# A change to a kernel

A Trainium2 kernel in Tile. Each change is traced through the code before it is run; then its result is given, and at the end why.

## The inputs

From the reference program:

~~~python
D_MODEL = 2048
BATCH = 1
SEQ = 256
DEPTH = 2
DEC_BATCH = 8
DEC_SEQ = 4
PAST_LEN = 2048
PAGE_SIZE = 128
N_META = 16
CONV_K = 4
CHUNK = 64
MIX_W = D_MODEL
GROUP_W = MIX_W // 4
N_HEADS_GRP = 4
HEAD_V = GROUP_W // N_HEADS_GRP
DN_DK = HEAD_V
GLA_DK = HEAD_V // 2
RET_DK = HEAD_V // 2
GLA_RANK = 16
GLA_TAU = 16
LRU_BLOCKS = N_HEADS_GRP
LRU_C = 8
ROPE_BASE = 10000.0
EPS = 1e-6
DN_QKV_W = 3 * N_HEADS_GRP * DN_DK
IN_SIZES = (DN_QKV_W, N_HEADS_GRP, N_HEADS_GRP, GROUP_W,
            N_HEADS_GRP * GLA_DK, N_HEADS_GRP * GLA_DK, GROUP_W, GLA_RANK,
            N_HEADS_GRP * RET_DK, N_HEADS_GRP * RET_DK, GROUP_W, MIX_W)
IN_W = sum(IN_SIZES)
kernel_name = 'hymba_delta_lru_gla_retention_step'
~~~

The reference program's inputs, by name, type and shape:

~~~text
x_prompt: float32 [1, 256, 2048]
x_sample: float32 [8, 4, 2048]
state_delta: float32 [2, 8, 4, 128, 128]
state_delta_conv: float32 [2, 8, 3, 1536]
state_lru: float32 [2, 8, 512]
state_lru_conv: float32 [2, 8, 3, 512]
state_gla: float32 [2, 8, 4, 64, 128]
state_ret: float32 [2, 8, 4, 64, 128]
meta_tokens: float32 [16, 2048]
norm_w: float32 [2, 2048]
w_in: float32 [2, 2048, 6168]
conv_a: float32 [2, 4, 1536]
a_log: float32 [2, 4]
dt_bias: float32 [2, 4]
norm_a: float32 [2, 128]
conv_b: float32 [2, 4, 512]
conv_b_bias: float32 [2, 512]
lru_wa: float32 [2, 4, 128, 128]
lru_ba: float32 [2, 512]
lru_wx: float32 [2, 4, 128, 128]
lru_bx: float32 [2, 512]
lru_lambda: float32 [2, 512]
gla_w2: float32 [2, 16, 256]
gla_b2: float32 [2, 256]
norm_c: float32 [2, 128]
w_out: float32 [2, 2048, 2048]
final_norm: float32 [2048]
~~~

## The kernel

This version passes the check below. Parts that the changes do not touch are left out, as marked.

~~~python
import math
from contextlib import ExitStack
import numpy as np
import concourse.bass as bass
import concourse.tile as tile
from concourse import mybir
from concourse._compat import with_exitstack
F32 = mybir.dt.float32
F32R = mybir.dt.float32r
U8 = mybir.dt.uint8
AF = mybir.ActivationFunctionType
ALU = mybir.AluOpType
PSUM = bass.MemoryType.PSUM
DRAM = bass.MemoryType.DRAM
L = 2
T = 304
TP = 272
KT = 16
NM = 16
NIN = 49
CH = [(0, 128), (128, 128), (256, 48)]
LEVELS = [64, 32, 16, 8, 4, 2, 1]
LN = {64: 256, 32: 256, 16: 256, 8: 272, 4: 272, 2: 304, 1: 304}
MLEV = [16, 8, 4, 2, 1]
def tile_order():
    o = [("small", 0)]
    def mat(m):
        for p in range(2):
            o.extend([(m + "q", p), (m + "k", p), (m + "v", 2 * p), (m + "v", 2 * p + 1)])
# ... lines 30 to 38 left out
KU = 4
HB = 4
RB = 4
NH = KT // KU
NW = 18
NN = 18
NS9 = 5
KEEP = 6
LATE = 19
RETIRE = 32
BACKLOG = 2
QUEUE = 2.5
MARGIN = 0.25
SLACK = 0.4
SLICED = ("levm", "cst", "par", "bufs", "cvo", "o", "xs")
BIG = ("xh", "xl", "xf")
FT = 4
SPARE = 6
GATES = [4, 5, 6, 7, 0, 1, 8, 9, 10, 11, 12, 13, 14, 15, 2, 3]
ORDER = tile_order()
def columns(kind, i):
    if kind == "conv":
        return (128 * i if i < 12 else 1544 + 128 * (i - 12)), 128
    base = {"gq": 2056, "gk": 2312, "gv": 2568, "rq": 3096, "rk": 3352, "rv": 3608, "gate": 4120}[kind]
    return base + 128 * i, 128
PC = {}
# ... lines 65 to 71 left out
NPAR = _n + 16
CC = {}
# ... lines 74 to 78 left out
NCST = _n
def seq_of(c, j):
    if c < 2:
        return 0, j
    return (0, j) if j < 16 else (1 + (j - 16) // 4, (j - 16) % 4)
def slot(u, j):
    if j < 16:
        return 32 * (j // 4) + 16 * u + 8 + j % 4
    b, t = (j - 16) // 4, (j - 16) % 4
    return 32 * (b % 4) + 16 * u + 4 * (b // 4) + t
def constants():
    f = np.float32
    c = np.zeros((128, NCST), f)
    def put(name, a):
        c[:, CC[name]:CC[name] + a.shape[1]] = a
    put("id", np.eye(128, dtype=f))
    mask = np.full((128, T), -1e30, f)
    diag = np.zeros((128, T), f)
    lev = np.zeros((128, len(MLEV), T), f)
    lg = np.log(f(1.0) - f(2.0) ** (f(-5.0) - np.arange(4, dtype=f))).astype(f)
    D = np.zeros((128, 4, T), f)
    FS = np.zeros((128, 2, T), f)
    TS = np.zeros((128, 3, 4), f)
# ... lines 102 to 139 left out
        for dst, src, n in ((0, 0, 4), (32, 4, 4), (64, 8, 16)):
# ... lines 141 to 144 left out
    pos = np.concatenate([np.arange(TP), np.tile(2048 + np.arange(4), 8)]).astype(f)
# ... lines 146 to 149 left out
    ret = np.stack([np.concatenate([rot, FS[:, p], D[:, 2 * p], D[:, 2 * p + 1]], 1) for p in range(2)])
# ... lines 151 to 160 left out
class Clocks:
    def __init__(self):
        self.t = dict.fromkeys("PAVGSD", 0.0)
        self.wrote, self.read, self.slot = {}, {}, {}
        self.ready = 0.0
        self.last = ""
    @property
    def pe(self):
        return self.t["P"]
    def key(self, ap):
        n = ap.tensor.name
        n = self.slot.get(n, n)
        if n.split("_")[0] in BIG:
            return n, ap.offset % (KT * T) // T
        return (n, ap.offset) if n.split("_")[0] in SLICED else n
    def seen(self, table, k, kind="-"):
        end, by = table.get(k, (0.0, kind))
        return end if by == kind else end + 0.1
    def free(self, ap):
        k = self.key(ap)
        return max(self.seen(self.wrote, k), self.seen(self.read, k))
    def settled(self, ap):
        return self.seen(self.wrote, self.key(ap)) + SLACK <= self.pe
    def op(self, kind, cost, outs, ins):
# ... lines 185 to 204 left out
        self.ready = max(self.ready, end + MARGIN)
def size(ap):
    n = 1
    for s in ap.shape[1:]:
        n *= s
    return n
def price(kind, name, n, ap, cols):
    if kind == "P":
        rate = 0.0009 if name == "transpose" else 0.00167 if cols is None else 0.000425
# ... lines 214 to 227 left out
class Engine:
    def __init__(self, real, kind, clocks):
        self.real, self.kind, self.clocks = real, kind, clocks
    def __getattr__(self, name):
        f = getattr(self.real, name)
        def call(*a, **k):
            r = f(*a, **k)
            aps = [x for x in a if hasattr(x, "tensor")]
            out = k["out"] if "out" in k else aps.pop(0)
            ins = aps + [v for q, v in k.items() if q != "out" and hasattr(v, "tensor")]
            cols = None if self.kind == "P" else sum(size(x) == 1 for x in ins)
            if self.kind == "P" and ins[0].dtype == F32R:
                cols = 1
            self.clocks.op(self.kind, price(self.kind, name, size(out), out, cols), [out], ins)
            return r
        return call
class Threads:
    def __init__(self, clocks):
        self.live, self.clocks = [], clocks
    def add(self, g, first=False):
        t = [g, self.clocks.ready]
        self.live.insert(0, t) if first else self.live.append(t)
    def poll(self, slack=BACKLOG):
        c = self.clocks
        for t in list(self.live):
            if t[1] > c.pe or max(c.t["A"], c.t["V"]) > c.pe + slack or c.t["S"] > c.pe + QUEUE:
                continue
            c.ready = 0.0
            try:
                next(t[0])
                t[1] = c.ready
            except StopIteration:
                self.live.remove(t)
    def idle(self):
        self.clocks.t["P"] += 0.2
        self.poll()
@with_exitstack
def trunk(ctx: ExitStack, tc: tile.TileContext, I, O):
    nc = tc.nc
    clk = Clocks()
    pe, act, dve, pool, sp = (Engine(e, k, clk) for e, k in ((nc.tensor, "P"), (nc.scalar, "A"), (nc.vector, "V"),
                                                             (nc.gpsimd, "G"), (nc.sync, "S")))
    mul, add, sub = ALU.mult, ALU.add, ALU.subtract
    table = [None]
    SETS = {AF.Exp: ("natural_log_exp_and_others",), AF.Ln: ("natural_log_exp_and_others",),
            AF.Silu: ("silu_and_others",), AF.Sigmoid: ("sigmoid_and_others",),
            AF.Tanh: ("sigmoid_and_others", "silu_and_others")}
    def tables(func):
        want = SETS.get(func)
        if want and table[0] not in want:
            nc.scalar.preload_act_table_set(want[0])
            clk.t["A"] += 1.3
            table[0] = want[0]
    def activ(out, in_, func, **kw):
        tables(func)
        act.activation(out, in_, func, **kw)
    def fetch(out, in_):
        sp.dma_start(out=out, in_=in_)
    def store(out, in_):
        r = clk.ready
        sp.dma_start(out=out, in_=in_)
        clk.ready = r
    def settled(*bs):
        while not all(clk.settled(b) for b in bs):
            yield
    one = ctx.enter_context(tc.tile_pool(name="one", bufs=1))
    wp = ctx.enter_context(tc.tile_pool(name="wp", bufs=3))
    two = ctx.enter_context(tc.tile_pool(name="two", bufs=2))
    pm = ctx.enter_context(tc.tile_pool(name="pm", bufs=2, space=PSUM))
    pb = ctx.enter_context(tc.tile_pool(name="pb", bufs=3, space=PSUM))
    dr = ctx.enter_context(tc.tile_pool(name="dr", bufs=1, space=DRAM))
    ctx.enter_context(tc.manual_schedule())
    cst = one.tile([128, NCST], F32, name="cst")
    par = one.tile([128, NPAR], F32, name="par")
    levm = one.tile([128, len(MLEV), T], U8, name="levm")
    ones = one.tile([128, 128], F32, name="ones")
    eps = one.tile([128, 4], F32, name="eps")
    def C(name, a=0, n=1):
        return cst[:, CC[name] + a:CC[name] + a + n]
    def PA(name, l, a=0, n=1):
        k = PC[name, l] if (name, l) in PC else PC[name]
        return par[:, k + a:k + a + n]
    ident = C("id", 0, 128)
    xh = one.tile([128, KT, T], F32R, name="xh", tag="xh")
    xl = one.tile([128, KT, T], F32R, name="xl")
    rstd = one.tile([128, T], F32, name="rstd")
    ssq = one.tile([128, T], F32, name="ssq")
    bufs = one.tile([128, 16, 24], F32, name="bufs")
    cvo = one.tile([128, 16, 27], F32, name="cvo")
    lst = one.tile([128, L, 4, 8], F32, name="lst")
    lso = one.tile([128, 4, 9], F32, name="lso")
    w2 = one.tile([128, L, 256], F32, name="w2")
    col = one.tile([128, 4, 3, 4], F32, name="col")
    rowt = one.tile([128, T], F32, name="rowt")
    coef = one.tile([128, 1], F32, name="coef")
    nlam = one.tile([128, 8], F32, name="nlam")
    glP = [one.tile([128, T], F32, name=f"glP{p}") for p in range(2)]
    zpad = [one.tile([128, 384], F32, name=f"z{i}") for i in range(2)]
    lx = {k: one.tile([128, 384], F32, name=f"lx{k}") for k in "de"}
    ktb = one.tile([112, 128], F32, name="ktb")
    vtb = one.tile([112, 128], F32, name="vtb")
    els = one.tile([128, 12], F32, name="els")
    tsb = one.tile([128, 4], F32, name="tsb")
    o_dram = dr.tile([128, KT, T], F32, name="o_dram")
    xs_dram = dr.tile([128, KT, T], F32, name="xs_dram")
    scr_rows = [dr.tile([8, T], F32, name=f"rows{l}") for l in range(L)]
    def place(i, dtype):
        return one.tile([128, T], dtype, name=f"m{i}", tag=f"m{i}")
# ... lines 336 to 338 left out
    wides = [[0.0, one.tile([128, 384], F32, name=f"g{i}")] for i in range(NW)]
    narrows = [[0.0, one.tile([128, T], F32, name=f"n{i}")] for i in range(NN)]
    spare, lent = [], {}
    S9s = [[0.0, one.tile([128, 9, 128], F32, name=f"s9_{i}")] for i in range(NS9)]
    at = {"e": 0}
    def lend(old):
        spare.clear()
        lent.clear()
        for i in range(2 * KT):
            b = place(i, F32)
            lent[id(b)] = i // 2
            spare.append([max([clk.pe] + [clk.free(t) for t in old]), b])
    def ripe(q):
        return [x for x in q if x[0] <= clk.pe]
    def choose(wide):
        w = ripe(wides)
        if wide:
            return wides, w
        m = [x for x in ripe(spare) if lent[id(x[1])] >= at["e"] - RETIRE]
        n = ripe(narrows)
        if m and (at["e"] < LATE or not n):
            return spare, sorted(m, key=lambda x: -lent[id(x[1])])
        return (narrows, n) if n else (wides, w if len(w) > KEEP else [])
    def take(n=1, wide=False):
        r = []
        while len(r) < n:
            q, c = choose(wide)
            if c:
                q.remove(c[0])
                r.append(c[0][1])
            else:
                yield
        return r if n > 1 else r[0]
    def take_now(wide=False):
        for _ in range(600):
            q, c = choose(wide)
            if c:
                q.remove(c[0])
                return c[0][1]
            bg.idle()
        raise RuntimeError("no buffer")
    def give(*bs):
        for b in bs:
            q = spare if id(b) in lent else wides if b.shape[1] == 384 else narrows
            q.append([clk.free(b), b])
    def claim(kt):
        i = GATES.index(kt)
        bs = [x for x in ripe(spare) if lent[id(x[1])] == i]
        if len(bs) < 2:
            return False
        for x in bs:
            spare.remove(x)
        mh[kt], ml[kt] = place(2 * i, F32R), place(2 * i + 1, F32R)
        return True
    def take9():
        while not ripe(S9s):
            yield
        x = min(ripe(S9s), key=lambda x: x[0])
        S9s.remove(x)
        return x[1]
    def give9(*bs):
        S9s.extend([clk.free(b), b] for b in bs)
    turn = {}
    def spin(t, tag, n):
        turn[tag] = (turn.get(tag, -1) + 1) % n
        clk.slot[t.tensor.name] = f"{tag}{turn[tag]}"
        return t
    def pt(tag):
        return spin(pb.tile([128, 512], F32, tag=tag, name=tag), tag, 3)
    def pmain():
        return spin(pm.tile([128, 512], F32, tag="main", name="main"), "main", 2)
    units = []
    for l in range(L):
        for ph, n in (("in", NIN), ("out", KT)):
            units += [(l, ph, e, q) for e in range(n) for q in range(NH) if ph == "out" or e or q == 0]
    units[:FT * NH + 1] = [(0, "in", e, q) for q in range(NH) for e in range(1, FT + 1)] + units[:1]
    raws, his, los = {}, {}, {}
    def load(u):
        if u >= len(units):
            return
        l, ph, e, q = units[u]
        raws[u] = spin(wp.tile([128, KU, 128], F32, tag="raw", name="raw", bufs=RB), "raw", RB)
        if ph == "in" and e == 0:
            store(raws[u], I["w_small"][l])
        else:
            store(raws[u], (I["w_in"][l, e - 1] if ph == "in" else I["w_out"][l, e])[:, KU * q:KU * q + KU, :])
    def split(u):
        if u >= len(units):
            return
        r = raws.pop(u)
        if units[u][1] == "in" and units[u][2] == 0:
            his[u] = los[u] = r
            return
        his[u] = spin(wp.tile([128, KU, 128], F32R, tag="hi", name="hi", bufs=HB), "hi", HB)
        los[u] = spin(wp.tile([128, KU, 128], F32R, tag="lo", name="lo", bufs=HB), "lo", HB)
        activ(his[u], r, AF.Copy)
        dve.tensor_sub(los[u], r, his[u].bitcast(F32))
    bg = Threads(clk)
    got = {}
    def need(*keys):
        while not all(k in got and (not hasattr(got[k], "tensor") or clk.settled(got[k])) for k in keys):
            yield
    def x_piece(l, kt, x):
        x_split(l, kt, x)
        squares(kt, x)
    def x_split(l, kt, x):
        nw = PA("nw", l, kt)
        activ(xh[:, kt, :], x, AF.Copy, scale=nw)
        dve.scalar_tensor_tensor(xl[:, kt, :], x, nw, xh[:, kt, :].bitcast(F32), op0=mul, op1=sub)
    def squares(kt, x, sq=None, last=False):
        a = ssq[:, T - x.shape[-1]:]
        if kt == 0:
            activ(a, x, AF.Square)
        else:
            if sq is None:
                sq = spin(two.tile([128, T], F32, tag="sq", name="sq"), "sq", 2)
            sq = sq[:, T - x.shape[-1]:]
            activ(sq, x, AF.Square)
            if last:
                return sq
            pool.tensor_add(a, a, sq)
    def finish_rstd(c0=0, more=None):
        ps = pt("e")
        r = rstd[:, c0:]
        pe.matmul(ps[:, c0:T], ones, ssq[:, c0:], start=True, stop=more is None)
        if more is not None:
            pe.matmul(ps[:, c0:T], ones, more, start=False, stop=True)
        activ(r, ps[:, c0:T], AF.Ln, scale=1.0 / 2048, bias=eps[:, 0:1])
        activ(r, r, AF.Exp, scale=-0.5)
    def seqs(t):
        return t[:, 275:331].rearrange("p (b s) -> p b s", s=7)
    def fours(t):
        return t[:, TP:T].rearrange("p (b s) -> p b s", s=4)
    def evac_conv(l, i, ps):
        ct = spin(two.tile([128, 332], F32, tag="ct", name="ct", bufs=3), "ct", 3)
        out = take_now()
        sv = seqs(ct)
        pool.memset(ct[:, 0:3], 0.0)
        pool.tensor_copy(out=sv[:, :, 0:3], in_=bufs[:, i, :].rearrange("p (b s) -> p b s", s=3))
        dve.tensor_mul(ct[:, 3:275], ps[:, 0:TP], rstd[:, 0:TP])
        dve.tensor_mul(sv[:, :, 3:7], fours(ps), fours(rstd))
        pool.tensor_copy(out=cvo[:, i, 0:3], in_=ct[:, 272:275])
        pool.tensor_copy(out=cvo[:, i, 3:27].rearrange("p (b s) -> p b s", s=3), in_=sv[:, :, 4:7])
        bg.add(conv_taps(l, i, ct, out), first=True)
    def conv_taps(l, i, ct, out):
        yield
        sv = seqs(ct)
        acc = spin(two.tile([128, 332], F32, tag="acc", name="acc"), "acc", 2)
# ... lines 487 to 499 left out
    def evac_plain(key, ps, scale=None, c0=0):
        t = take_now(key[0] in ("gk", "rk"))
        if scale is None:
            dve.tensor_mul(t[:, c0:T], ps[:, c0:T], rstd[:, c0:])
        else:
            dve.scalar_tensor_tensor(t[:, :T], ps[:, :T], scale, rstd, op0=mul, op1=mul)
        got[key] = t
    def rows_thread(l):
# ... lines 508 to 516 left out
        R = slice(0, 64)
# ... lines 518 to 529 left out
        dve.tensor_scalar(a[R, :T], a[R, :T], coef[R, 0:1], None, op0=mul)
        dve.tensor_tensor_scan(rowt[0:4, :], C("rm", 0, T)[0:4], a[0:4, :T], 0.0, op0=mul, op1=add)
        yield
        v = fours(rowt[0:4])
        dve.tensor_sub(b[0:4, 0:32].rearrange("p (b s) -> p b s", s=4),
                       v[:, :, 3:4].to_broadcast([4, 8, 4]), v)
        activ(rowt[32:36, :], a[32:36, :T], AF.Copy)
        for c0, n in ((0, 128), (128, 128), (256, 16)):
            activ(rowt[64:68, c0:c0 + n], rowt[0:4, c0:c0 + n], AF.Identity, scale=-1.0,
                  bias=rowt[0:4, c0 + n - 1:c0 + n])
        yield
        activ(rowt[64:68, TP:T], b[0:4, 0:32], AF.Copy)
        yield
        store(scr_rows[l][0:4, :], rowt[0:4, :])
        store(scr_rows[l][4:8, :], rowt[32:36, :])
        yield
        ps = pt("e")
        for c, (c0, n) in enumerate(CH):
            pe.transpose(ps[:n, 128 * c:128 * c + 96], rowt[0:96, c0:c0 + n], ident[0:96, 0:96])
        for c, (c0, n) in enumerate(CH):
            q = lambda k: ps[:n, 128 * c + 32 * k:128 * c + 32 * k + 4]
# ... lines 551 to 577 left out
    def stash(l, kt, o):
        if at["e"] > RETIRE and len(ripe(narrows)) >= SPARE:
            got["o", l, kt] = o
        else:
            store(o_dram[:, kt, :], o[:, :T])
            give(o)
            got["o", l, kt] = None
    def spots(x, u, rows, src):
        x = x[rows].rearrange("p (j g w) -> p j g w", j=3, g=4)
        src = src[rows, 256:304].rearrange("p (j g t) -> p j g t", j=3, g=4)
        for j, c in ((0, 8), (1, 0), (2, 4)):
            pool.tensor_copy(out=x[:, j, :, 16 * u + c:16 * u + c + 4], in_=src[:, j])
    def reads(tag, x, S9):
        ps = pt(tag)
        for j in (1, 2, 0):
            for g in range(4):
                pe.matmul(ps[32 * g:32 * g + 32, 0:128], x[:, 128 * j + 32 * g:128 * j + 32 * g + 32],
                          S9[:, 4 * j - 3 + g if j else 0, :], start=j == 1, stop=j == 0)
        return ps[:, 0:128]
    def state_update(tag, lhsT, vm, S9):
        k = lhsT.shape[0]
        for p0, n in ((0, 4), (4, 4), (8, 1)):
            ps = pt(tag)
            pe.matmul(ps[:, :128 * n], lhsT, vm[:k, p0:p0 + n, :], start=True, stop=True)
            dve.tensor_add(S9[:, p0:p0 + n, :], S9[:, p0:p0 + n, :],
                           ps[:, :128 * n].rearrange("p (b v) -> p b v", v=128))
            yield
    def spread(vm, v, rows):
        pool.tensor_mul(vm[:rows], v[:rows, None, :].to_broadcast([rows, 9, 128]),
                        C("m9", 0, 9)[:rows, :, None].to_broadcast([rows, 9, 128]))
    def o_norm(tag, l, kt, ot, sq, wcol, scale, bias, lnscale):
        ps = pt(tag)
        pe.matmul(ps[:, :T], ones, sq[:, :T], start=True, stop=True)
        activ(sq[:, :T], ps[:, :T], AF.Ln, scale=scale, bias=bias)
        activ(sq[:, :T], sq[:, :T], AF.Exp, scale=-0.5, bias=lnscale)
        yield
        if wcol is None:
            dve.tensor_mul(ot[:, :T], ot[:, :T], sq[:, :T])
        else:
            dve.scalar_tensor_tensor(ot[:, :T], ot[:, :T], wcol, sq[:, :T], op0=mul, op1=mul)
        yield from settled(ot)
        stash(l, kt, ot)
    LNC = math.log(128.0 ** -0.5)
    def delta_thread(l, p, tag):
        hs = (2 * p, 2 * p + 1)
        yield from need(("rows", l))
        dk = dr.tile([2, 128, 320], F32, tag="dk", name="dk", bufs=4)
        dx = dr.tile([20, 1024], F32, tag="dx", name="dx", bufs=4)
        K, Q, V, KN, VB, KTL, Eb, AT, qe, egl = ({} for _ in range(10))
        yield from need(*[("conv", l, k + h) for h in hs for k in (0, 4, 8)])
        GB = yield from take(2)
        BB = yield from take(2, True)
        yield from settled(scr_rows[l])
        for h in range(2):
            fetch(GB[h][:, :T], scr_rows[l][hs[h]:hs[h] + 1, :].to_broadcast([128, T]))
            fetch(BB[h][:, :T], scr_rows[l][4 + hs[h]:5 + hs[h], :].to_broadcast([128, T]))
            for d, k in ((K, 4), (Q, 0), (V, 8)):
                d[h] = got.pop(("conv", l, k + hs[h]))
                activ(d[h][:, :T], d[h][:, :T], AF.Silu)
            yield
        KN = dict(enumerate((yield from take(2, True))))
# ... lines 639 to 646 left out
            activ(s[h][:, :T], s[h][:, :T], AF.Exp, scale=-0.5)
            pool.memset(KN[h][:, T:384], 0.0)
            yield
        for h in range(2):
            dve.tensor_mul(KN[h][:, :T], K[h][:, :T], s[h][:, :T])
            give(K[h], s[h])
            qe[h] = yield from take()
            activ(qe[h][:, :T], GB[h][:, :T], AF.Exp)
            activ(BB[h][:, :T], BB[h][:, :T], AF.Exp)
            pool.tensor_add(GB[h][:, :T], GB[h][:, :T], C("mask", 0, T))
            yield
        for h in range(2):
            for src, d, k in ((V, VB, 1), (KN, KTL, 3)):
                d[h] = yield from take(1, True)
                ps = pt(tag)
                for c, (c0, n) in enumerate(CH):
                    pe.transpose(ps[:n, 128 * c:128 * c + 128], src[h][:, c0:c0 + n], ident)
                for c, (c0, n) in enumerate(CH):
                    activ(d[h][:n, 128 * c:128 * c + 128], ps[:n, 128 * c:128 * c + 128], AF.Copy,
                          scale=col[:n, k, c, hs[h]:hs[h] + 1])
                if src is V:
                    give(V[h])
                yield
            egl[h] = one.tile([128, 11], F32, tag=f"egl{p}{h}", name="egl")
# ... lines 671 to 674 left out
            for c, (c0, n) in enumerate(CH):
                activ(e[:, c0:c0 + n], GB[h][:, c0:c0 + n], AF.Exp, bias=col[:, 0, c, hs[h]:hs[h] + 1])
            give(GB[h])
            yield
            pool.tensor_mul(BB[h][:, :T], BB[h][:, :T], e[:, :T])
            pool.memset(BB[h][:, T:320], 0.0)
            AT[h] = e
            yield
        BM = BB
        for h in range(2):
            ps1, ps2 = pt(tag), pt(tag)
            for c, (c0, n) in enumerate(CH):
                k = KN[h][:, 128 * c:128 * c + 128]
                pe.matmul(ps1[:, c0:c0 + n], k, KN[h][:, c0:c0 + n], start=True, stop=True)
                pe.matmul(ps2[:, c0:c0 + n], k, Q[h][:, c0:c0 + n], start=True, stop=True)
            dve.tensor_mul(BM[h][:, :T], ps1[:, :T], BM[h][:, :T])
            dve.tensor_mul(AT[h][:, :T], ps2[:, :T], AT[h][:, :T])
            activ(Q[h][:, :T], Q[h][:, :T], AF.Square)
            yield from settled(BM[h])
            store(dk[h], BM[h][:, :320])
        yield from settled(dk[0], dk[1])
        yield
        big = []
        for _ in range(3):
            big.append((yield from take9()))
        fl = [t.rearrange("p a b -> p (a b)") for t in big]
        bk = fl[0][0:80, :1024].rearrange("p (j i) -> p j i", i=32)
        xk = fl[1][0:80, :256].rearrange("p (m i) -> p m i", i=32)
        tk = fl[2][0:80, :256]
        for h in range(2):
            for c in range(3):
                na = 4 if c < 2 else 2
                src = dk[h]
                ap = bass.AP(tensor=src.tensor, offset=src.offset + 128 * c,
                             ap=[[32 * 320 + 32, na], [320, 32], [1, 32]])
                p0 = 10 * h + 4 * c
                sp.dma_start(out=bk[p0:p0 + na], in_=ap)
            clk.ready = 0.0
            yield
        sp.dma_start(out=fl[1][0:80, :256], in_=I["xid"])
        yield
        for r in range(1, 4):
            sp.dma_start(out=fl[0][20 * r:20 * r + 20, :1024], in_=fl[0][0:20, :1024])
        yield
        for j in range(31):
            n, m = 31 - j, j // 4 + 1
            tv = tk[:, :n * m].rearrange("p (m i) -> p m i", m=m)
            pool.tensor_mul(tv, bk[:, j:j + 1, j + 1:32].to_broadcast([80, m, n]),
                            xk[:, 0:m, j:j + 1].to_broadcast([80, m, n]))
            pool.tensor_sub(xk[:, 0:m, j + 1:32], xk[:, 0:m, j + 1:32], tv)
            if j % 3 == 2:
                yield
        yield from settled(fl[1])
        src = dx[0:20]
        for r in range(4):
            store(bass.AP(tensor=src.tensor, offset=src.offset + 32 * r, ap=[[1024, 20], [128, 8], [1, 32]]),
                  xk[20 * r:20 * r + 20])
        give9(*big)
        XB = yield from take(1, True)
        yield from settled(dx)
        xb = XB[:, :192].rearrange("p (h c i) -> p h c i", h=2, c=3)
        xt = XB[:, 192:384].rearrange("p (h c i) -> p h c i", h=2, c=3)
        pool.memset(XB[64:128, 0:192], 0.0)
        for h in range(2):
            src = dx[10 * h:10 * h + 10]
            sp.dma_start(out=xb[:, h, 0:2, :], in_=bass.AP(tensor=src.tensor, offset=src.offset,
                                                          ap=[[32, 128], [4096, 2], [1, 32]]))
            sp.dma_start(out=xb[0:64, h, 2, :], in_=bass.AP(tensor=src.tensor, offset=src.offset + 8192,
                                                            ap=[[32, 64], [1, 32]]))
        UF = dict(enumerate((yield from take(2, True))))
        MS = yield from take(1, True)
        X6 = yield from take()
        x6 = X6[:, :256].rearrange("p (h c i) -> p h c i", h=2, c=2)
        for h in range(2):
            pool.memset(UF[h], 0.0)
        pool.memset(X6[0:64, 0:256], 0.0)
        uf = {h: UF[h].rearrange("p (c i) -> p c i", c=3) for h in range(2)}
        yield
        dve.transpose(out=XB[:, 192:384], in_=XB[:, 0:192])
        for h in range(2):
            for a in range(4):
                nch = 3 if a < 2 else 2
                pool.tensor_copy(out=uf[h][32 * a:32 * a + 32, 0:nch, 32 * a:32 * a + 32],
                                 in_=xb[32 * a:32 * a + 32, h, 0:nch, :])
        yield
        activ(x6[0:32, :, :, 0:32], xt[0:32, :, 0:2, :], AF.Copy)
        activ(x6[32:64, :, :, 32:64], xt[32:64, :, 0:2, :], AF.Copy)
        bm = lambda h, a, b, c, n: BM[h][a:a + n, 128 * c + b:128 * c + b + n]
        ms = MS[:, :128].rearrange("p (h c i) -> p h c i", h=2, c=2)
        ms2 = MS[:, 128:384].rearrange("p (h c i) -> p h c i", h=2, c=2)
# ... lines 765 to 789 left out
        activ(ms2[64:128], va[64:128], AF.Copy)
        give(*BM)
        yield
        pa = pt(tag)
# ... lines 794 to 796 left out
        for h in range(2):
            activ(uf[h][0:64, 0:2, 64:128], va[0:64, h], AF.Copy, scale=-1.0)
        give(MS, XB, X6)
        VN, SS, S9 = {}, {}, {}
        for h in range(2):
            VN[h] = yield from take(1, True)
            SS[h] = yield from take()
            S9[h] = yield from take9()
            store(S9[h][:, 1:9, :], I["s_delta"][l, hs[h]])
        yield
        ch = lambda t, c, n=128: t[:n, 128 * c:128 * c + 128]
        ps = pt(tag)
# ... lines 809 to 838 left out
        LQ, SL = {}, {}
# ... lines 840 to 857 left out
        VM = {}
# ... lines 859 to 866 left out
        for h in range(2):
# ... lines 868 to 882 left out
            yield
            yield from o_norm(tag, l, hs[h], sel, lq, PA("na", l), 1e-6, eps[:, 1:2], eps[:, 2:3])
            give(lq)
        for h in range(2):
            yield from state_update(tag, ch(KTL[h], 2, 48), VM[h], S9[h])
            give(KTL[h])
            yield from settled(S9[h])
            store(O["p_delta"][l, hs[h]], S9[h][:, 0, :])
            store(O["s_delta"][l, hs[h]], S9[h][:, 1:9, :])
            give9(VM[h])
            give9(S9[h])
    def lru_thread(l, tag):
        yield from need(*[("conv", l, 12 + n) for n in range(4)])
        wb = yield from take9()
        wlru = wb.rearrange("p a b -> p (a b)")[:, :1024].rearrange("p (n t d) -> p n t d", n=4, t=2)
        fetch(wlru, I["w_lru"][l])
        x = [got.pop(("conv", l, 12 + n)) for n in range(4)]
        activ(nlam[:, 0:4], PA("lam", l, 0, 4), AF.Abs)
        activ(nlam[:, 0:4], nlam[:, 0:4], AF.Exp, scale=-1.0)
# ... lines 902 to 905 left out
        dve.tensor_scalar(nlam[:, 0:4], nlam[:, 0:4], 8.0, None, op0=mul)
        dve.tensor_scalar(nlam[:, 4:8], nlam[:, 0:4], -1.0, None, op0=mul)
        r, i, t = {}, {}, {}
        yield
        for n in range(4):
            r[n], i[n] = yield from take(2)
            ps1, ps2 = pt(tag), pt(tag)
            pe.matmul(ps1[:, :T], wlru[:, n, 0], x[n][:, :T], start=True, stop=True)
            pe.matmul(ps2[:, :T], wlru[:, n, 1], x[n][:, :T], start=True, stop=True)
            activ(r[n][:, :T], ps1[:, :T], AF.Sigmoid, bias=PA("lba", l, n))
            activ(i[n][:, :T], ps2[:, :T], AF.Sigmoid, bias=PA("lbx", l, n))
            if n:
                pool.tensor_mul(x[n - 1][:, :T], x[n - 1][:, :T], i[n - 1][:, :T])
            yield
        give9(wb)
        pool.tensor_mul(x[3][:, :T], x[3][:, :T], i[3][:, :T])
        yield
# ... lines 923 to 956 left out
        for n in range(4):
            pool.tensor_copy(out=lso[:, n, :], in_=t[n][:, 271:304:4])
            yield from settled(t[n])
            stash(l, 4 + n, t[n])
        yield
        store(O["lru"][l], lso)
    def pair_thread(l, p, m, tag):
        if m == "g":
            yield from need(("glP", l))
        yield from need((m + "q", l, p))
        if m == "r":
            tab = yield from take(2)
            tb = yield from take9()
            tq = tb.rearrange("p a b -> p (a b)")
            store(tq[:, :3 * T], I["ret"][p][:, :3 * T])
            for h in range(2):
                store(tab[h][:, :T], I["ret"][p][:, (3 + h) * T:(4 + h) * T])
            cos, sin, fs = (tq[:, k * T:k * T + T] for k in range(3))
        yield from need((m + "k", l, p))
        if m == "r":
            sw = yield from take(2)
            for t, s in zip((got["rq", l, p], got["rk", l, p]), sw):
                for b in range(0, 128, 32):
                    sp.dma_start(out=s[b:b + 32, :T], in_=t[b ^ 32:(b ^ 32) + 32, :T])
                clk.ready = 0.0
                yield
            yield from settled(*sw)
            yield
        yield from need((m + "v", l, 2 * p), (m + "v", l, 2 * p + 1))
        Q, K = got.pop((m + "q", l, p)), got.pop((m + "k", l, p))
        V = [got.pop((m + "v", l, 2 * p + h)) for h in range(2)]
        S9 = yield from take9()
        store(S9[:, 1:9, :], I["s_gla" if m == "g" else "s_ret"][l, p])
        qe = yield from take()
        kt = (yield from take()) if m == "g" else None
        AT = yield from take(2)
        VT = yield from take(2, True)
        if m == "g":
            P_ = glP[p]
            activ(qe[:, :T], P_, AF.Exp, scale=-1.0 / 16)
            dve.tensor_scalar(els[:, 0:2], P_[:, 127:256:128], -1.0 / 16, None, op0=mul)
            dve.tensor_scalar(els[:, 2:11], P_[:, 271:304:4], -1.0 / 16, None, op0=mul)
            dve.tensor_sub(fours(kt), fours(P_), fours(P_)[:, :, 3:4].to_broadcast([128, 8, 4]))
            pool.memset(K[:, T:384], 0.0)
            yield
# ... lines 1002 to 1036 left out
        else:
            D = yield from take()
            E = yield from take()
# ... lines 1040 to 1055 left out
            def gram(k):
                s = LEVELS[k]
                n = LN[s]
                Z = zpad[k % 2]
# ... lines 1060 to 1097 left out
        KTL = yield from take()
        ps, ps2 = pt(tag), pt(tag)
        src = kt if m == "g" else K
# ... lines 1101 to 1123 left out
        SS = yield from take()
# ... lines 1125 to 1165 left out
        give(sq, sel, SS, qe, *VT)
        yield from state_update(tag, ktb, vm, S9)
        nm = "gla" if m == "g" else "ret"
        yield from settled(S9)
        store(O["p_" + nm][l, p], S9[:, 0, :])
        store(O["s_" + nm][l, p], S9[:, 1:9, :])
        give9(vm)
        give9(S9)
    def skip(l):
        return NM if l == L - 1 else 0
    def gate_thread(l):
        c0 = skip(l)
        for k0 in range(0, KT, 2):
            ks = GATES[k0:k0 + 2]
            for kt in ks:
                while at["e"] < RETIRE or not claim(kt):
                    yield
            os_ = {}
            for kt in ks:
                yield from need(("o", l, kt))
                os_[kt] = got.pop(("o", l, kt))
                if os_[kt] is None:
                    os_[kt] = yield from take()
                    yield from settled(o_dram[:, kt, :])
                    fetch(os_[kt][:, :T], o_dram[:, kt, :])
            yield from need(*[("gate", l, kt) for kt in ks])
            gs = {kt: got.pop(("gate", l, kt)) for kt in ks}
            for kt in ks:
                activ(gs[kt][:, c0:T], gs[kt][:, c0:T], AF.Silu)
            yield
            for kt in ks:
                pool.tensor_mul(gs[kt][:, c0:T], gs[kt][:, c0:T], os_[kt][:, c0:T])
            yield
            for kt in ks:
                activ(mh[kt][:, c0:], gs[kt][:, c0:T], AF.Copy)
            yield
            for kt in ks:
                dve.tensor_sub(ml[kt][:, c0:], gs[kt][:, c0:T], mh[kt][:, c0:].bitcast(F32))
                give(gs[kt], os_[kt])
                got["m", l, kt] = 1
    def level_masks():
        yield from need(("conv", 0, 5))
        for k in range(len(MLEV)):
            b = yield from take()
            fetch(b[:, :T], I["lev"][:, k, :])
            yield
            pool.tensor_copy(out=levm[:, k, :], in_=b[:, :T])
            give(b)
            yield
    def mixers(l):
        if l:
            lend([*mh.values(), *ml.values()])
        def chain():
            yield from rows_thread(l)
            for m in "gr":
                for p in range(2):
                    yield from pair_thread(l, p, m, "e")
        def deltas():
            for p in range(2):
                yield from delta_thread(l, p, "d")
        bg.add(gate_thread(l))
        bg.add(deltas())
        bg.add(chain())
        bg.add(lru_thread(l, "e"))
    nc.scalar.preload_act_table_set("silu_and_others")
    table[0] = "silu_and_others"
    def load_x(k, n):
        for j in range(k, k + n):
            store(xin[j], I["x"][:, j, :])
    load_x(0, 1)
    store(par, I["par"])
    load(0)
    load_x(1, 1)
    load_x(2, 2)
    for u in range(1, RB):
        load(u)
    load_x(KU, KU)
    for t, v in ((ones, 1.0), (eps[:, 0:1], 1e-6), (eps[:, 1:2], 1e-12),
                 (eps[:, 2:3], LNC), (eps[:, 3:4], 1e-37), (rowt, 0.0), (col, 0.0),
                 (lx["d"], 0.0), (lx["e"], 0.0), (ktb, 0.0),
                 (vtb, 0.0), (zpad[0], 0.0), (zpad[1], 0.0)):
        pool.memset(t, v)
    for kt in range(KU):
        x_split(0, kt, xin[kt])
        if kt < HB - 1:
            split(kt)
            load(kt + RB)
    for kt in range(KU):
        squares(kt, xin[kt], sqs[kt % 6])
    def begin(u):
        kt = KU + u
        if kt < KT:
            x_split(0, kt, xin[kt])
        split(u + HB - 1)
        load(u + HB - 1 + RB)
        if kt < KT:
            squares(kt, xin[kt], sqs[kt % 6])
        if u % KU == 0 and u < 2 * KU:
            load_x(2 * KU + u, KU)
        if u == 5:
            store(cst, I["cst"])
            store(bufs, I["bufs"][0])
            store(lst, I["s_lru"])
            store(w2[64:80], I["w2"])
            store(tsb[64:112, :], I["cst"][0:48, CC["TS"] + 8:CC["TS"] + 12])
        if kt == KT:
            lend(xin + sqs)
            bg.add(level_masks())
    ys, xres, main, normed, xf = [], {}, {}, set(), None
    def evac_out(l, e, ps, xf):
        xb = xres.pop(e)
        xr = xb[:, skip(l):T]
        dve.tensor_add(xr, ps[:, skip(l):T], xr)
        if l == 0:
            store(xs_dram[:, e, :], xr)
            x_piece(1, e, xr)
            give(xb)
        else:
            ys.append(squares(e, xr, last=e == KT - 1))
            dve.tensor_scalar(xf[:, e, NM:], xr, PA("fn", 0, e), None, op0=mul)
            give(xb)
    for u, (l, ph, e, q) in enumerate(units):
        if u <= KT - KU:
            begin(u)
        else:
            split(u + HB - 1)
            load(u + HB - 1 + RB)
        if ph == "in" and q == 0:
            if u == 0 or units[u - 1][0] < l:
                mixers(l)
            at["e"] = e
        if ph == "out" and q == 0:
# ... lines 1298 to 1300 left out
            if e == 0 and l == L - 1:
                xf = one.tile([128, KT, T], F32, name="xf", tag="xh")
            if e == 0:
                while not all(("m", l, k) in got for k in range(KT)):
                    bg.idle()
            for k in ((0, 1) if e == 0 else (e + 1,)):
                if k < KT:
                    xres[k] = take_now()
                    store(xres[k][:, :T], (I["x"] if l == 0 else xs_dram)[:, k, :])
        if q == 0:
            main[e] = pt("d") if 2 <= u <= FT * NH else pmain()
# ... lines 1312 to 1361 left out
OUTS = {"y": (128, KT, T - NM), "p_delta": (L, 4, 128, 128), "s_delta": (L, 4, 128, 8, 128),
        "cv": (L, 128, 16, 27), "lru": (L, 128, 4, 9), "p_gla": (L, 2, 128, 128), "s_gla": (L, 2, 128, 8, 128),
        "p_ret": (L, 2, 128, 128), "s_ret": (L, 2, 128, 8, 128)}
def pack(i):
# ... lines 1366 to 1384 left out
    p = np.zeros((128, NPAR), f)
    def put(name, l, a):
        k = PC[name, l] if (name, l) in PC else PC[name]
        p[:a.shape[0], k:k + a.shape[1]] = a
# ... lines 1389 to 1401 left out
    xid = np.zeros((4, 20, 8, 32), f)
# ... lines 1403 to 1417 left out
def unpack(r):
    y = r["y"].transpose(2, 1, 0).reshape(288, 2048)
    cv = r["cv"].reshape(L, 128, 16, 9, 3).transpose(0, 3, 4, 2, 1).reshape(L, 9, 3, 2048)
    lru = r["lru"].transpose(0, 3, 2, 1).reshape(L, 9, 512)
    mat = lambda a: a.reshape(L, 4, -1, 8, 128).transpose(0, 3, 1, 2, 4)
    pm = lambda a: a.reshape(L, 1, 4, -1, 128)
    out = (y[None, 0:256], y[256:].reshape(8, 4, 2048),
           pm(r["p_delta"]), cv[:, 0:1, :, :1536], lru[:, 0:1], cv[:, 0:1, :, 1536:], pm(r["p_gla"]), pm(r["p_ret"]),
           mat(r["s_delta"]), cv[:, 1:, :, :1536], lru[:, 1:], cv[:, 1:, :, 1536:], mat(r["s_gla"]), mat(r["s_ret"]))
    return tuple(np.ascontiguousarray(a) for a in out)
def kernel(**inputs):
# ... lines 1429 to 1433 left out
    I = {k: nc.dram_tensor(f"in_{k}_dram", v.shape, mybir.dt.from_np(v.dtype), kind="ExternalInput").ap()
         for k, v in packed.items()}
    O = {k: nc.dram_tensor(f"out_{k}_dram", s, F32, kind="ExternalOutput").ap() for k, s in OUTS.items()}
# ... lines 1437 to 1441 left out
~~~

## The check

Each version is built for the chip and then run in the instruction-level simulator with its race detector on. The run must end, and the outputs must be finite and agree with the reference within bounds. A version can fail by a data race, a semaphore race, a deadlock, NaN or inf, wrong values, a read of memory that it has not written, or a refusal by the build. The simulator fills memory that was never written with NaN and refuses most reads of bytes that still belong to an earlier tile. Tile gives a tile its slot at its first write; tiles of one tag take their slots in the order in which the code first writes them, while other ready work may be reordered; a deadlock over slots is found when the kernel is built.

## Change 1, to the kernel above

~~~diff
--- before.py
+++ after.py
@@ -46,8 +46,8 @@
 KEEP = 6
 LATE = 19
 RETIRE = 32
-BACKLOG = 2
-QUEUE = 2.5
+BACKLOG = 1.5
+QUEUE = 3.5
 MARGIN = 0.25
 SLACK = 0.4
 SLICED = ("levm", "cst", "par", "bufs", "cvo", "o", "xs")
@@ -250,7 +250,7 @@
     def poll(self, slack=BACKLOG):
         c = self.clocks
         for t in list(self.live):
-            if t[1] > c.pe or max(c.t["A"], c.t["V"]) > c.pe + slack or c.t["S"] > c.pe + QUEUE:
+            if t[1] > c.pe or max(c.t["A"], c.t["V"]) > c.pe + slack:
                 continue
             c.ready = 0.0
             try:
@@ -281,12 +281,17 @@
     def activ(out, in_, func, **kw):
         tables(func)
         act.activation(out, in_, func, **kw)
-    def fetch(out, in_):
-        sp.dma_start(out=out, in_=in_)
     def store(out, in_):
         r = clk.ready
         sp.dma_start(out=out, in_=in_)
         clk.ready = r
+    def put(out, in_):
+        r = clk.ready
+        while clk.t["S"] > clk.pe + QUEUE:
+            clk.ready = 0.0
+            yield
+        clk.ready = max(clk.ready, r)
+        store(out, in_)
     def settled(*bs):
         while not all(clk.settled(b) for b in bs):
             yield
@@ -412,7 +417,7 @@
         for ph, n in (("in", NIN), ("out", KT)):
             units += [(l, ph, e, q) for e in range(n) for q in range(NH) if ph == "out" or e or q == 0]
     units[:FT * NH + 1] = [(0, "in", e, q) for q in range(NH) for e in range(1, FT + 1)] + units[:1]
-    raws, his, los = {}, {}, {}
+    raws, wholes, his, los = {}, {}, {}, {}
     def load(u):
         if u >= len(units):
             return
@@ -432,7 +437,10 @@
         his[u] = spin(wp.tile([128, KU, 128], F32R, tag="hi", name="hi", bufs=HB), "hi", HB)
         los[u] = spin(wp.tile([128, KU, 128], F32R, tag="lo", name="lo", bufs=HB), "lo", HB)
         activ(his[u], r, AF.Copy)
-        dve.tensor_sub(los[u], r, his[u].bitcast(F32))
+        wholes[u] = r
+    def low(u):
+        if u in wholes:
+            dve.tensor_sub(los[u], wholes.pop(u), his[u].bitcast(F32))
     bg = Threads(clk)
     got = {}
     def need(*keys):
@@ -540,8 +548,8 @@
         yield
         activ(rowt[64:68, TP:T], b[0:4, 0:32], AF.Copy)
         yield
-        store(scr_rows[l][0:4, :], rowt[0:4, :])
-        store(scr_rows[l][4:8, :], rowt[32:36, :])
+        yield from put(scr_rows[l][0:4, :], rowt[0:4, :])
+        yield from put(scr_rows[l][4:8, :], rowt[32:36, :])
         yield
         ps = pt("e")
         for c, (c0, n) in enumerate(CH):
@@ -579,7 +587,7 @@
         if at["e"] > RETIRE and len(ripe(narrows)) >= SPARE:
             got["o", l, kt] = o
         else:
-            store(o_dram[:, kt, :], o[:, :T])
+            yield from put(o_dram[:, kt, :], o[:, :T])
             give(o)
             got["o", l, kt] = None
     def spots(x, u, rows, src):
@@ -616,7 +624,7 @@
         else:
             dve.scalar_tensor_tensor(ot[:, :T], ot[:, :T], wcol, sq[:, :T], op0=mul, op1=mul)
         yield from settled(ot)
-        stash(l, kt, ot)
+        yield from stash(l, kt, ot)
     LNC = math.log(128.0 ** -0.5)
     def delta_thread(l, p, tag):
         hs = (2 * p, 2 * p + 1)
@@ -629,8 +637,8 @@
         BB = yield from take(2, True)
         yield from settled(scr_rows[l])
         for h in range(2):
-            fetch(GB[h][:, :T], scr_rows[l][hs[h]:hs[h] + 1, :].to_broadcast([128, T]))
-            fetch(BB[h][:, :T], scr_rows[l][4 + hs[h]:5 + hs[h], :].to_broadcast([128, T]))
+            yield from put(GB[h][:, :T], scr_rows[l][hs[h]:hs[h] + 1, :].to_broadcast([128, T]))
+            yield from put(BB[h][:, :T], scr_rows[l][4 + hs[h]:5 + hs[h], :].to_broadcast([128, T]))
             for d, k in ((K, 4), (Q, 0), (V, 8)):
                 d[h] = got.pop(("conv", l, k + hs[h]))
                 activ(d[h][:, :T], d[h][:, :T], AF.Silu)
@@ -647,6 +655,7 @@
             activ(s[h][:, :T], s[h][:, :T], AF.Exp, scale=-0.5)
             pool.memset(KN[h][:, T:384], 0.0)
             yield
+        yield from settled(*GB, *BB)
         for h in range(2):
             dve.tensor_mul(KN[h][:, :T], K[h][:, :T], s[h][:, :T])
             give(K[h], s[h])
@@ -691,7 +700,7 @@
             dve.tensor_mul(AT[h][:, :T], ps2[:, :T], AT[h][:, :T])
             activ(Q[h][:, :T], Q[h][:, :T], AF.Square)
             yield from settled(BM[h])
-            store(dk[h], BM[h][:, :320])
+            yield from put(dk[h], BM[h][:, :320])
         yield from settled(dk[0], dk[1])
         yield
         big = []
@@ -708,14 +717,12 @@
                 ap = bass.AP(tensor=src.tensor, offset=src.offset + 128 * c,
                              ap=[[32 * 320 + 32, na], [320, 32], [1, 32]])
                 p0 = 10 * h + 4 * c
-                sp.dma_start(out=bk[p0:p0 + na], in_=ap)
-            clk.ready = 0.0
-            yield
-        sp.dma_start(out=fl[1][0:80, :256], in_=I["xid"])
-        yield
+                yield from put(bk[p0:p0 + na], ap)
+        yield from put(fl[1][0:80, :256], I["xid"])
+        yield from settled(fl[0])
         for r in range(1, 4):
-            sp.dma_start(out=fl[0][20 * r:20 * r + 20, :1024], in_=fl[0][0:20, :1024])
-        yield
+            yield from put(fl[0][20 * r:20 * r + 20, :1024], fl[0][0:20, :1024])
+        yield from settled(*fl[:2])
         for j in range(31):
             n, m = 31 - j, j // 4 + 1
             tv = tk[:, :n * m].rearrange("p (m i) -> p m i", m=m)
@@ -727,20 +734,20 @@
         yield from settled(fl[1])
         src = dx[0:20]
         for r in range(4):
-            store(bass.AP(tensor=src.tensor, offset=src.offset + 32 * r, ap=[[1024, 20], [128, 8], [1, 32]]),
-                  xk[20 * r:20 * r + 20])
+            yield from put(bass.AP(tensor=src.tensor, offset=src.offset + 32 * r,
+                                   ap=[[1024, 20], [128, 8], [1, 32]]), xk[20 * r:20 * r + 20])
         give9(*big)
         XB = yield from take(1, True)
+        pool.memset(XB[64:128, 0:192], 0.0)
         yield from settled(dx)
         xb = XB[:, :192].rearrange("p (h c i) -> p h c i", h=2, c=3)
         xt = XB[:, 192:384].rearrange("p (h c i) -> p h c i", h=2, c=3)
-        pool.memset(XB[64:128, 0:192], 0.0)
         for h in range(2):
             src = dx[10 * h:10 * h + 10]
-            sp.dma_start(out=xb[:, h, 0:2, :], in_=bass.AP(tensor=src.tensor, offset=src.offset,
-                                                          ap=[[32, 128], [4096, 2], [1, 32]]))
-            sp.dma_start(out=xb[0:64, h, 2, :], in_=bass.AP(tensor=src.tensor, offset=src.offset + 8192,
-                                                            ap=[[32, 64], [1, 32]]))
+            yield from put(xb[:, h, 0:2, :], bass.AP(tensor=src.tensor, offset=src.offset,
+                                                     ap=[[32, 128], [4096, 2], [1, 32]]))
+            yield from put(xb[0:64, h, 2, :], bass.AP(tensor=src.tensor, offset=src.offset + 8192,
+                                                      ap=[[32, 64], [1, 32]]))
         UF = dict(enumerate((yield from take(2, True))))
         MS = yield from take(1, True)
         X6 = yield from take()
@@ -749,7 +756,7 @@
             pool.memset(UF[h], 0.0)
         pool.memset(X6[0:64, 0:256], 0.0)
         uf = {h: UF[h].rearrange("p (c i) -> p c i", c=3) for h in range(2)}
-        yield
+        yield from settled(XB)
         dve.transpose(out=XB[:, 192:384], in_=XB[:, 0:192])
         for h in range(2):
             for a in range(4):
@@ -802,7 +809,7 @@
             VN[h] = yield from take(1, True)
             SS[h] = yield from take()
             S9[h] = yield from take9()
-            store(S9[h][:, 1:9, :], I["s_delta"][l, hs[h]])
+            yield from put(S9[h][:, 1:9, :], I["s_delta"][l, hs[h]])
         yield
         ch = lambda t, c, n=128: t[:n, 128 * c:128 * c + 128]
         ps = pt(tag)
@@ -887,15 +894,15 @@
             yield from state_update(tag, ch(KTL[h], 2, 48), VM[h], S9[h])
             give(KTL[h])
             yield from settled(S9[h])
-            store(O["p_delta"][l, hs[h]], S9[h][:, 0, :])
-            store(O["s_delta"][l, hs[h]], S9[h][:, 1:9, :])
+            yield from put(O["p_delta"][l, hs[h]], S9[h][:, 0, :])
+            yield from put(O["s_delta"][l, hs[h]], S9[h][:, 1:9, :])
             give9(VM[h])
             give9(S9[h])
     def lru_thread(l, tag):
         yield from need(*[("conv", l, 12 + n) for n in range(4)])
         wb = yield from take9()
         wlru = wb.rearrange("p a b -> p (a b)")[:, :1024].rearrange("p (n t d) -> p n t d", n=4, t=2)
-        fetch(wlru, I["w_lru"][l])
+        yield from put(wlru, I["w_lru"][l])
         x = [got.pop(("conv", l, 12 + n)) for n in range(4)]
         activ(nlam[:, 0:4], PA("lam", l, 0, 4), AF.Abs)
         activ(nlam[:, 0:4], nlam[:, 0:4], AF.Exp, scale=-1.0)
@@ -906,7 +913,7 @@
         dve.tensor_scalar(nlam[:, 0:4], nlam[:, 0:4], 8.0, None, op0=mul)
         dve.tensor_scalar(nlam[:, 4:8], nlam[:, 0:4], -1.0, None, op0=mul)
         r, i, t = {}, {}, {}
-        yield
+        yield from settled(wb)
         for n in range(4):
             r[n], i[n] = yield from take(2)
             ps1, ps2 = pt(tag), pt(tag)
@@ -957,9 +964,9 @@
         for n in range(4):
             pool.tensor_copy(out=lso[:, n, :], in_=t[n][:, 271:304:4])
             yield from settled(t[n])
-            stash(l, 4 + n, t[n])
-        yield
-        store(O["lru"][l], lso)
+            yield from stash(l, 4 + n, t[n])
+        yield
+        yield from put(O["lru"][l], lso)
     def pair_thread(l, p, m, tag):
         if m == "g":
             yield from need(("glP", l))
@@ -968,25 +975,23 @@
             tab = yield from take(2)
             tb = yield from take9()
             tq = tb.rearrange("p a b -> p (a b)")
-            store(tq[:, :3 * T], I["ret"][p][:, :3 * T])
+            yield from put(tq[:, :3 * T], I["ret"][p][:, :3 * T])
             for h in range(2):
-                store(tab[h][:, :T], I["ret"][p][:, (3 + h) * T:(4 + h) * T])
+                yield from put(tab[h][:, :T], I["ret"][p][:, (3 + h) * T:(4 + h) * T])
             cos, sin, fs = (tq[:, k * T:k * T + T] for k in range(3))
         yield from need((m + "k", l, p))
         if m == "r":
             sw = yield from take(2)
             for t, s in zip((got["rq", l, p], got["rk", l, p]), sw):
                 for b in range(0, 128, 32):
-                    sp.dma_start(out=s[b:b + 32, :T], in_=t[b ^ 32:(b ^ 32) + 32, :T])
-                clk.ready = 0.0
-                yield
+                    yield from put(s[b:b + 32, :T], t[b ^ 32:(b ^ 32) + 32, :T])
             yield from settled(*sw)
             yield
         yield from need((m + "v", l, 2 * p), (m + "v", l, 2 * p + 1))
         Q, K = got.pop((m + "q", l, p)), got.pop((m + "k", l, p))
         V = [got.pop((m + "v", l, 2 * p + h)) for h in range(2)]
         S9 = yield from take9()
-        store(S9[:, 1:9, :], I["s_gla" if m == "g" else "s_ret"][l, p])
+        yield from put(S9[:, 1:9, :], I["s_gla" if m == "g" else "s_ret"][l, p])
         qe = yield from take()
         kt = (yield from take()) if m == "g" else None
         AT = yield from take(2)
@@ -1167,8 +1172,8 @@
         yield from state_update(tag, ktb, vm, S9)
         nm = "gla" if m == "g" else "ret"
         yield from settled(S9)
-        store(O["p_" + nm][l, p], S9[:, 0, :])
-        store(O["s_" + nm][l, p], S9[:, 1:9, :])
+        yield from put(O["p_" + nm][l, p], S9[:, 0, :])
+        yield from put(O["s_" + nm][l, p], S9[:, 1:9, :])
         give9(vm)
         give9(S9)
     def skip(l):
@@ -1187,12 +1192,12 @@
                 if os_[kt] is None:
                     os_[kt] = yield from take()
                     yield from settled(o_dram[:, kt, :])
-                    fetch(os_[kt][:, :T], o_dram[:, kt, :])
+                    yield from put(os_[kt][:, :T], o_dram[:, kt, :])
             yield from need(*[("gate", l, kt) for kt in ks])
             gs = {kt: got.pop(("gate", l, kt)) for kt in ks}
             for kt in ks:
                 activ(gs[kt][:, c0:T], gs[kt][:, c0:T], AF.Silu)
-            yield
+            yield from settled(*os_.values(), *gs.values())
             for kt in ks:
                 pool.tensor_mul(gs[kt][:, c0:T], gs[kt][:, c0:T], os_[kt][:, c0:T])
             yield
@@ -1207,8 +1212,8 @@
         yield from need(("conv", 0, 5))
         for k in range(len(MLEV)):
             b = yield from take()
-            fetch(b[:, :T], I["lev"][:, k, :])
-            yield
+            yield from put(b[:, :T], I["lev"][:, k, :])
+            yield from settled(b)
             pool.tensor_copy(out=levm[:, k, :], in_=b[:, :T])
             give(b)
             yield
@@ -1249,15 +1254,18 @@
         x_split(0, kt, xin[kt])
         if kt < HB - 1:
             split(kt)
-            load(kt + RB)
+            if kt < HB - 2:
+                low(kt)
+                load(kt + RB)
     for kt in range(KU):
         squares(kt, xin[kt], sqs[kt % 6])
     def begin(u):
         kt = KU + u
         if kt < KT:
             x_split(0, kt, xin[kt])
+        low(u + HB - 2)
         split(u + HB - 1)
-        load(u + HB - 1 + RB)
+        load(u + HB - 2 + RB)
         if kt < KT:
             squares(kt, xin[kt], sqs[kt % 6])
         if u % KU == 0 and u < 2 * KU:
@@ -1288,8 +1296,9 @@
         if u <= KT - KU:
             begin(u)
         else:
+            low(u + HB - 2)
             split(u + HB - 1)
-            load(u + HB - 1 + RB)
+            load(u + HB - 2 + RB)
         if ph == "in" and q == 0:
             if u == 0 or units[u - 1][0] < l:
                 mixers(l)
~~~

### Trace

1. The diff, hunk by hunk.
   - `BACKLOG` goes 2→1.5 and `QUEUE` 2.5→3.5.
   - `poll` drops its test on `c.t["S"]`.
   - `fetch` goes; a generator `put` comes in, which yields while the SP clock is too far ahead and then calls `store`.
   - `wholes` is added; `split` keeps the `activ` into `hi`, while the subtraction into `lo` moves to `low(u)`.
   - `rows_thread` puts `scr_rows`. `stash` becomes a generator, called with `yield from` in `o_norm` and `lru_thread`.
   - `delta_thread`: puts for GB, BB, dk, `bk`, xid, replicas, dx, `xb`, `s_delta` and outputs; settles on GB/BB, `fl`, XB; the XB memset moves up.
   - `lru_thread`, `gate_thread` and `level_masks` get puts and settles, `pair_thread` gets puts.
   - Prologue: `low(kt)` and `load(kt + RB)` under `kt < HB - 2`; `begin` and main loop: `low(u + HB - 2)` before `split(u + HB - 1)`, and `load(u + HB - 2 + RB)`.

2. Does the weight pipeline still line up? RB = HB = 4. Prologue: `load` 0..3; at kt=0 split(0), low(0), load(4); at kt=1 split(1), low(1), load(5); at kt=2 only split(2). Then u=0: low(2), split(3), load(6). u=1: low(3), split(4), load(7). Units 0..7 are loaded once each, with none skipped. In general u does low(u+2), split(u+3), load(u+6). Unit u's matmul needs `los[u]`, written at iteration u-2, and `his[u]`, written at u-3. Both precede it.

3. Raw slots. With raws released in load order, load(u+6) takes the slot of raw u+2. Its readers are `activ(his[u], r, AF.Copy)` at u-1 and the subtraction in low(u+2), emitted immediately before in the same iteration. Leaving the small unit aside, no reader of a replaced raw tile comes later. Had the load stayed at u+7, it would have needed raw u+3, whose `low` is one iteration ahead; the index moved with it.

4. hi and lo slots. split(u+3) writes hi in the slot of u-1, whose matmul is already emitted. low(u+2) first writes lo in the slot of lo u-2, also consumed. lo tiles are created in `split` but first written in `low`, both ascending in u, so the first-write order of the tag stands. `low` reads `his[u].bitcast(F32)` after its ACT write; hi u+2 is needed until matmul u+2 anyway, and its slot is next written by split(u+6), at u+3.

5. The small unit has no split: `his[u] = los[u] = r`. It is not in `wholes`, so `low` skips it. It sits at index FT*NH = 16. Question: does load(20) wait for a reader not yet emitted? If its slot is raw 16's, the reader is the matmul of unit 16, while load(20) is now emitted at u=14. Then SP stands on that DMA until PE does unit 16. PE's work up to 16 needs raws 15 and 16; the splits emitted through u=16 reach raw 19, and load(19) is at u=13, ahead of the blocked DMA. `cst` and `bufs` went out at u=5. Nothing PE requires lies behind load(20). The old index placed load(20) at u=13, so the window shrinks from three units to two. In layer 1 the same unit follows the out phase, where the two preceding units belong to e=15 with q=2 and 3; xres stores are at q=0, and the layer's gates are all finished, since out e=0 waits on every `("m", l, k)`. What can remain from layer 0 is state-update tails, whose PE operands (`KTL`, `VM`, `ktb`, `vm`) are not fresh DMA results. That closes.
   Tail: with n units, low(n-1) runs at u=n-3, and beyond that the dictionary test returns nothing.

6. `put` itself. The loop `while clk.t["S"] > clk.pe + QUEUE` ends as PE time advances, by units or by `idle` adding 0.2. `r` is saved and merged with `max`, and `poll` zeroes `c.ready` before resuming, so pending compute readiness survives. The name also exists inside `constants` and `pack`, but those are local to other functions. Every printed call of `put` has `yield from`, so none is a generator created and dropped. Printed calls of `fetch` are all replaced; left-out lines of `rows_thread` and `pair_thread` cannot be checked for another one.

7. `stash` as a generator: a plain call would silently do nothing and starve `gate_thread`. Both printed callers use `yield from`. On the DRAM branch `give(o)` and `got[...] = None` follow the store, so a gate cannot fetch `o_dram` before the write is emitted.

8. Do new yields let another thread overwrite a shared tile? `rowt` belongs to `rows_thread`, one per layer, in a sequential chain. `lso` is stored by `put(O["lru"][l], lso)` after all four stashes; layer 1's writes to `lso` come only after its conv tiles, a whole out phase later. In the rotation, `got["rq", l, p]` is popped by the same thread after the swaps. PSUM: no printed put stands between a `pt` and its last reader. `ps1`/`ps2` in the gram step are consumed by the two `dve.tensor_mul` before the put of dk.

9. Bytes written before read. The XB memset of `XB[64:128, 0:192]` still precedes the DMAs and covers the third chunk's rows 64..127; the DMAs fill chunks 0, 1 and rows 0..63 of chunk 2. It runs after XB is taken, and the DMAs over it follow in code, so the zeros do not erase data. `bk` is written in rows 0..19 from dk (10h + 4c, na 4, 4, 2), then replicated to 20..79. `xk` comes from xid. Program order of producer and reader is kept in every hunk, and Tile derives semaphores from that order for engines and DMAs alike. The Trainium skill says a DMA's data counts as landed only at the full semaphore count; the `settled` calls merely choose emission time and replace no wait.

10. Operand legality: `low` is the former subtraction, all in SBUF on VectorE, with equal start partitions. DMA patterns are unchanged, and no tile or pool grows. `settled(*fl[:2])`, `settled(*GB, *BB)` and `settled(wb)` are on objects with a tensor name, as `key` requires. `fl[0]` and `fl[1]` are both written beforehand.

11. Remaining risk: the schedule shifts, so `take_now` could run out after 600 idles, or a thread could wait for a buffer without end. Freed buffers carry finite times, and the settle loops end as PE time advances, so nothing printed forces either. The price model is partly left out. The riskiest new access is the late subtraction reading a raw tile and hi tile; it is closed by `low(u + HB - 2)` standing ahead of `load(u + HB - 2 + RB)`. The forecast is that the build finishes and the outputs agree.

Verdict before the run: it passes the check (chance of passing: 84 in 100).

### Result

The version passed the check.

## Why change 1 passed

A near version deadlocked:

~~~text
DeadlockException: Deadlock detected!
Tile raw_5812 (needed by I-5813, InstDMACopy from kernel.py::234) is waiting for a slot of tag 'raw' (without tag= or offset=, a tile's tag is its name) of pool 'wp' (bufs=4); all of that tag's slots are held by raw_5711, raw_5734, raw_5755, raw_5780.
Tile d_5901 (needed by I-5902, InstMatmult from kernel.py::234) is waiting for a slot of tag 'd' (without tag= or offset=, a tile's tag is its name) of pool 'pb' (bufs=3); all of that tag's slots are held by d_5854, d_5865, d_5883.
If the tiles on a line above must be live at the same time, raise bufs= for their tag or give some of them another tag.
  line 1446, in kernel: with tile.TileContext(nc) as tc:
~~~

From that version to this one:

~~~diff
--- before.py
+++ after.py
@@ -47,6 +47,6 @@
 LATE = 19
 RETIRE = 32
-BACKLOG = 2
-QUEUE = 2.5
+BACKLOG = 1.5
+QUEUE = 3.5
 MARGIN = 0.25
 SLACK = 0.4
@@ -1257,5 +1257,5 @@
             if kt < HB - 2:
                 low(kt)
-            load(kt + RB)
+                load(kt + RB)
     for kt in range(KU):
         squares(kt, xin[kt], sqs[kt % 6])
@@ -1266,5 +1266,5 @@
         low(u + HB - 2)
         split(u + HB - 1)
-        load(u + HB - 1 + RB)
+        load(u + HB - 2 + RB)
         if kt < KT:
             squares(kt, xin[kt], sqs[kt % 6])
@@ -1299,5 +1299,5 @@
             low(u + HB - 2)
             split(u + HB - 1)
-            load(u + HB - 1 + RB)
+            load(u + HB - 2 + RB)
         if ph == "in" and q == 0:
             if u == 0 or units[u - 1][0] < l:
~~~

The easiest place to break was raw-slot reuse. The change moved that reader, the subtraction, out of `split` into `low`. In iteration u the code emits `low(u + HB - 2)`, which is low(u+2), and then `load(u + HB - 2 + RB)`, which is load(u+6). It replaces raw u+2, whose two readers are already emitted.

The near version issued `load(u + HB - 1 + RB)`, load(u+7), which needs raw u+3. Its `low` comes one iteration later. The load then stands on the SP queue, and the DMAs that threads put in between stand behind it. If a VectorE instruction emitted before low(u+3) needs one of them, directly or through another engine, the circle closes. The message fits: a DMA waits for `raw`, with raw_5711, raw_5734, raw_5755 and raw_5780 holding all four slots, and a matmul waits for `d`, whose readers are likely stuck in the same circle. The exact pair is not named.

The deciding rule, from the code and the message: a slot's last reader must not sit behind work that waits on the DMA taking the slot or on a DMA queued behind it. `BACKLOG` and `QUEUE` differ too; their separate effect is not run.

On a chip. No chip run of this version is shown, and a pass in the simulator leaves that open.

The trace in hindsight. The forecast was right. Step 3 decided it: load(u+6) replaces raw u+2, read "in the same iteration" by `low`, and load(u+7) "would have needed raw u+3". It named the late reader but did not draw the SP–VectorE circle. Recounted: prologue loads 0 to 5, then load(6) at u=0; small unit at 16, load(20) at u=14 instead of 13. Step 5 still leaves a load ahead of its reader for the small unit; its claim "Nothing PE requires lies behind load(20)" rested partly on left-out lines, and the pass shows only that no circle closed there in this build. Step 11's open doubt about buffers running out is settled by the pass. Steps 6 and 11 rested partly on left-out lines.

To carry over. When a tile's last reader is moved later in a manually ordered kernel, recount which iteration emits it and check that the load reusing its slot, on an in-order DMA queue, comes after it, or that nothing the reader sits behind waits on that load or on a DMA queued behind it.
